# A change to a kernel

A Trainium2 kernel in Tile for eight cores. Each change is traced through the code before it is run; then its result is given, and at the end why.

## The inputs

From the reference program:

~~~python
D_MODEL = 1024
BATCH = 1
SEQ = 512
DEPTH = 2
D_MIX = D_MODEL
D_S5 = D_MIX // 2
S5_GROUP = 16
S5_GROUPS = D_S5 // S5_GROUP
S5_STATE = 64
DT_MIN = 0.001
DT_MAX = 0.1
D_GLA = D_MIX - D_S5
GLA_HEADS = 4
GLA_DV = D_GLA // GLA_HEADS
GLA_DK = GLA_DV // 2
GLA_KDIM = GLA_HEADS * GLA_DK
GLA_GATE_RANK = 16
GLA_GATE_NORM = 16.0
GLA_CHUNK = 64
D_IN = D_S5 + 2 * GLA_KDIM + 2 * D_GLA + GLA_GATE_RANK
D_FF = 256 * (-(-(8 * D_MODEL) // (3 * 256)))
EPS = 1e-6
kernel_name = "hymba_s5_gla_hybrid_trunk"
_drawn_inputs = setup_float32
def setup_float32(seed: int = 0) -> dict:
    key = jax.random.key(0)
    ks = jax.random.split(key, 22)
    n_idx = jnp.arange(S5_STATE, dtype=jnp.float32)
    lam_im = jnp.broadcast_to(jnp.pi * n_idx, (DEPTH, S5_GROUPS, S5_STATE))
    return {
        'x': _normal(ks[0], (BATCH, SEQ, D_MODEL), 1.0),
        'norm_mix': 1.0 + _normal(ks[1], (DEPTH, D_MODEL), 0.02),
        'w_in': _normal(ks[2], (DEPTH, D_MODEL, D_IN), D_MODEL ** -0.5),
        's5_lam_re': -0.5 + _normal(ks[3], (DEPTH, S5_GROUPS, S5_STATE), 0.01),
        's5_lam_im': lam_im + _normal(ks[4], (DEPTH, S5_GROUPS, S5_STATE), 0.01),
        's5_b_re': _normal(ks[5], (DEPTH, S5_GROUPS, S5_STATE, S5_GROUP), (2 * S5_GROUP) ** -0.5),
        's5_b_im': _normal(ks[6], (DEPTH, S5_GROUPS, S5_STATE, S5_GROUP), (2 * S5_GROUP) ** -0.5),
        's5_c_re': _normal(ks[7], (DEPTH, S5_GROUPS, S5_GROUP, S5_STATE), S5_STATE ** -0.5),
        's5_c_im': _normal(ks[8], (DEPTH, S5_GROUPS, S5_GROUP, S5_STATE), S5_STATE ** -0.5),
        's5_d': _normal(ks[9], (DEPTH, D_S5), 1.0),
        's5_log_step': jax.random.uniform(ks[10], (DEPTH, S5_GROUPS), jnp.float32,
                                          minval=math.log(DT_MIN), maxval=math.log(DT_MAX)),
        's5_w_glu': _normal(ks[11], (DEPTH, D_S5, D_S5), D_S5 ** -0.5),
        's5_b_glu': _normal(ks[12], (DEPTH, D_S5), 0.02),
        's5_out_norm': 1.0 + _normal(ks[13], (DEPTH, D_S5), 0.02),
        'gla_w_gate': _normal(ks[14], (DEPTH, GLA_GATE_RANK, GLA_KDIM), GLA_GATE_RANK ** -0.5),
        'gla_b_gate': _normal(ks[15], (DEPTH, GLA_KDIM), 0.1),
        'gla_out_norm': 1.0 + _normal(ks[16], (DEPTH, D_GLA), 0.02),
        'w_out': _normal(ks[17], (DEPTH, D_MIX, D_MODEL), D_MIX ** -0.5),
        'norm_ffn': 1.0 + _normal(ks[18], (DEPTH, D_MODEL), 0.02),
        'w_ffn_in': _normal(ks[19], (DEPTH, D_MODEL, 2 * D_FF), D_MODEL ** -0.5),
        'w_ffn_out': _normal(ks[20], (DEPTH, D_FF, D_MODEL), D_FF ** -0.5),
        'norm_final': 1.0 + _normal(ks[21], (D_MODEL,), 0.02),
    }
def setup_float32(seed=0):
    import zlib
    import numpy as np
    out = dict(_drawn_inputs(seed))
    spreads = {}
    factors = {'s5_lam_re': 8.0,
     's5_b_glu': 7.353,
     's5_out_norm': 3.119,
     'gla_out_norm': 5.718,
     'norm_ffn': 3.112,
     'norm_final': 2.749}
    for name, (base, spread) in spreads.items():
        noise = np.random.default_rng([zlib.crc32(name.encode()), seed]).standard_normal(out[name].shape)
        drawn = base * np.exp(spread * noise) if base else spread * noise
        out[name] = __import__('jax').numpy.asarray(drawn.astype(out[name].dtype))
    for name, factor in factors.items():
        out[name] = (out[name] * factor).astype(out[name].dtype)
    return out
def setup_inputs():
    return {k: jnp.asarray(v).astype(jnp.bfloat16) for k, v in setup_float32(0).items()}
~~~

## The kernel

This version passes the check below. Parts that the changes do not touch are left out, as marked.

~~~python
import heapq
import math
from concourse import mybir
import concourse.bass as bass
from concourse.masks import make_identity
A = mybir.ActivationFunctionType
O = mybir.AluOpType
BF = mybir.dt.bfloat16
F32 = mybir.dt.float32
GROUPS = [list(range(8))]
NL = 2
NH = 2
TB = 512 // NH
TR = TB // 8
L = 8
NC = TB // L
NP = TB // 128
FFT = [(0, 128), (128, 128), (256, 96)]
EPS = 1e-6
START = {"PE": 10.4, "DVE": 10.45, "ACT": 11.1, "POOL": 9.7}
HT_A, HT_B, S5_0 = 11.5, 13.6, 10.6
ACTSET = "natural_log_exp_and_others"
def input_shard_spec():
    ax = ("core_a", "core_b", "hbm")
    return {
        "s5_lam_re": (None, ax, None),
        "s5_lam_im": (None, ax, None),
# ... lines 28 to 37 left out
class Ev:
    def __init__(self):
        self.t, self.waiters = None, []
class Join:
    def __init__(self, *gens):
        self.gens = gens
class Node:
    def __init__(self, gen, parent, bias):
        self.gen, self.parent, self.bias, self.left, self.t = gen, parent, bias, 0, 0.0
NOWAIT = "nowait"
LAT = 0.15
class Order:
    def __init__(self):
        self.free = {}
        self.ready = self.end = 0.0
        self.evs = []
        self.heap, self.n = [], 0
    def note(self, eng, cost, lat=LAT):
        st = max(self.ready, self.free.get(eng, 0.0))
        self.free[eng] = st + cost
        self.last = st + cost
        self.end = max(self.end, st + cost + lat)
    def push(self, node, t):
        node.t = t
        self.n += 1
        heapq.heappush(self.heap, (t + node.bias, self.n, node))
    def set(self, ev):
        self.evs.append(ev)
    def run(self, *gens):
        for bias, g in gens:
            self.push(Node(g, None, bias), 0.0)
        while self.heap:
            _, _, node = heapq.heappop(self.heap)
            self.ready = self.end = self.last = node.t
            try:
                y = next(node.gen)
                done = False
            except StopIteration:
                y, done = None, True
            for ev in self.evs:
                ev.t = self.end
                for wnode in ev.waiters:
                    self.push(wnode, max(wnode.t, ev.t))
            self.evs = []
            if done:
                p = node.parent
                if p is not None:
                    p.left -= 1
                    p.t = max(p.t, self.end)
                    if p.left == 0:
                        self.push(p, p.t)
            elif isinstance(y, Join):
                node.left, node.t = len(y.gens), self.end
                for g in y.gens:
                    self.push(Node(g, node, node.bias), self.end)
            elif isinstance(y, Ev):
                if y.t is None:
                    node.t = self.end
                    y.waiters.append(node)
                else:
                    self.push(node, max(self.end, y.t))
            elif y is NOWAIT:
                self.push(node, self.last)
            else:
                self.push(node, self.end + (y or 0.0))
class Eng:
    def __init__(self, eng, name, order):
        self.eng, self.name, self.order, self.inst = eng, name, order, None
    def cost(self, fn, out, a, k):
        n = 1
        for d in out.shape[1:]:
            n *= d
        if self.name == "PE":
            return max(0.027, n * 0.6e-3), 0.22
        if self.name == "ACT":
            return 0.07 + n * 0.84e-3 + (0.09 if "bias" in k else 0.0), LAT
        if self.name == "POOL":
            return 0.26 + n * 1.25e-3, LAT
        aps = [out] + [x for x in a[1:] if hasattr(x, "dtype")]
        wide = any(x.dtype == F32 for x in aps)
        f = 2.0 if "scan" in fn else 1.0 if wide or "scalar_tensor" in fn else 0.5
        return (0.13 if "scalar_tensor" in fn else 0.068) + n * 1.04e-3 * f, LAT
    def __getattr__(self, name):
        fn = getattr(self.eng, name)
        def call(*a, **k):
            self.inst = fn(*a, **k)
            out = a[0] if a else k["out"]
            c, lat = self.cost(name, out, a, k)
            self.order.note(self.name, c, lat)
            return self.inst
        return call
class K:
    def __init__(self, tc, ins, out):
        self.tc, self.nc, self.ins, self.out = tc, tc.nc, ins, out
        nc = self.nc
        self.o = Order()
        self.v = Eng(nc.vector, "DVE", self.o)
        self.pe = Eng(nc.tensor, "PE", self.o)
        self.ac = Eng(nc.scalar, "ACT", self.o)
        self.po = Eng(nc.gpsimd, "POOL", self.o)
        self.slots, self.slotw = {}, {}
    def psum(self, shape, dt, kind, h):
        tag = f"{kind}_{h}"
        big = kind == "big"
        self.slots.setdefault(tag, 2 if big else 1)
        while not self.slots[tag]:
            ev = Ev()
            self.slotw.setdefault(tag, []).append(ev)
            yield ev
        self.slots[tag] -= 1
        return (self.pb if big else self.ps).tile(shape, dt, name=tag, tag=tag)
    def free(self, kind, h):
        tag = f"{kind}_{h}"
        self.slots[tag] += 1
        if self.slotw.get(tag):
            self.o.set(self.slotw[tag].pop(0))
    def act(self, out, in_, func, **kw):
        return self.ac.activation(out, in_, func, **kw)
    def f(self, shape, name):
        return self.w.tile(shape, F32, name=name)[:]
    def after(self, inst, anchor):
        self.tc.add_manual_dep(inst.ins, anchor.ins.name,
                               mybir.DependencyInfo(mybir.DependencyClass.Sync, mybir.DependencyReason.DATA), reason="pace")
    def small(self, eng, name, shape, src, dt=BF):
        t = self.w.tile(shape, dt, name=name)
        eng.dma_start(out=t[:], in_=src)
        return t
    def loads_first(self):
        nc, ins, w = self.nc, self.ins, self.w
# ... lines 167 to 170 left out
        self.xrow = [w.tile([TR, 1024], BF, name=f"xrow{h}") for h in range(NH)]
        for h in range(NH):
            sp.dma_start(out=self.xrow[h][:], in_=ins["x"][0, bass.ds(pid * TR + h * TB, TR), :])
        self.win = [w.tile([128, 8, 336], BF, name=f"win{l}") for l in range(NL)]
        self.wglu = [w.tile([128, 4, 512], BF, name=f"wglu{l}") for l in range(NL)]
        self.wffo = [w.tile([128, 3, 1024], BF, name=f"wffo{l}") for l in range(NL)]
# ... lines 177 to 181 left out
    def loads_pool(self):
        ins, po = self.ins, self.nc.gpsimd
        self.bpar = [self.small(po, f"b{n}", [128, NL * 2, 16], ins[f"s5_b_{n}"].rearrange("l (j g) p h -> (g p) (l j) h", j=2)) for n in ("re", "im")]
        self.cnat = [self.small(po, f"c{n}nat", [128, 64], ins[f"s5_c_{n}"].rearrange("l g h p -> (l g h) p")) for n in ("re", "im")]
    def loads_second(self):
        ins, w, sp = self.ins, self.w, self.nc.sync
        small = self.small
        for _ in self.load_win(0):
            pass
        self.grow = w.tile([24, 128], BF, name="grow")
        sp.dma_start(out=self.grow[0:16], in_=ins["norm_ffn"].rearrange("l (k p) -> (l k) p", p=128))
        sp.dma_start(out=self.grow[16:24], in_=ins["norm_final"].rearrange("(k p) -> k p", p=128))
        self.wgate = w.tile([80, NL, 64], BF, name="wgate")
# ... lines 195 to 197 left out
        self.bglu = w.tile([1, NL, 512], BF, name="bglu")
# ... lines 199 to 201 left out
    def load_win(self, l):
# ... lines 203 to 212 left out
        ):
            s = src[:, :, 2048:2064] if off is None else src[:, :, bass.ds(off, n)]
            yield self.nc.sync.dma_start(out=self.win[l][:, :, dst:dst + n], in_=s)
    def load_glu(self, l):
        yield self.nc.sync.dma_start(out=self.wglu[l][:], in_=self.ins["s5_w_glu"][l].rearrange("(p g) n -> p g n", g=4))
    def load_out(self, l):
        self.wout.append(self.w.tile([128, 8, 1024], BF, name="wout"))
        for z in (1, 0):
            src = self.ins["w_out"][l, z * 512:(z + 1) * 512].rearrange("(p g) n -> p g n", g=4)
            for q in range(2):
                yield self.nc.sync.dma_start(out=self.wout[l][:, 4 * z + 2 * q:4 * z + 2 * q + 2, :], in_=src[:, 2 * q:2 * q + 2])
    def load_ffi(self, l):
        self.wffi.append(self.w.tile([128, 8, 704], BF, name="wffi"))
        src = self.ins["w_ffn_in"][l].rearrange("(k p) n -> p k n", p=128)
        for q in range(2):
            for z in range(2):
                yield self.nc.sync.dma_start(out=self.wffi[l][:, 4 * q:4 * q + 4, z * 352:(z + 1) * 352],
                                             in_=src[:, 4 * q:4 * q + 4, bass.ds(self.pid * 352 + z * 2816, 352)])
    def load_ffo(self, l):
        for kt, (m0, mn) in enumerate(FFT):
            yield self.nc.sync.dma_start(out=self.wffo[l][0:mn, kt, :], in_=self.ins["w_ffn_out"][l, m0:m0 + mn, :])
    def paced(self, loads, cost, gap):
        for i in loads:
            if self.v.inst is not None:
                self.after(i, self.v.inst)
            o = self.o
            o.ready += 2.0
            o.note("DMA", cost, 0.0)
            o.end = max(o.last - 2.0, o.ready - 2.0)
            yield gap
    def loader(self):
        yield self.evHT[1]
        yield from self.paced(self.load_glu(0), 1.6, 0.0)
        yield from self.paced(self.load_out(0), 1.6, 0.0)
        yield from self.paced(self.load_ffi(0), 1.1, 0.4)
        yield from self.paced(self.load_ffo(0), 0.7, 0.4)
        yield from self.paced(self.load_win(1), 0.75, 1.0)
        yield from self.paced(self.load_glu(1), 1.6, 2.0)
        yield from self.paced(self.load_ffo(1), 0.7, 1.5)
        yield self.evrows
        yield from self.paced(self.load_out(1), 1.6, 2.0)
        yield self.evffn
        yield from self.paced(self.load_ffi(1), 1.1, 1.5)
    def consts(self):
# ... lines 257 to 259 left out
        self.ident = w.tile([128, 128], BF, name="ident")
        make_identity(nc, self.ident[:])
        NK = L + 1 + NC + 1
        self.kvec = w.tile([128, NK], F32, name="kvec")
        g.iota(self.kvec[:, 0:L + 1], pattern=[[1, L + 1]], base=0, channel_multiplier=0, allow_small_or_imprecise_dtypes=True)
        g.iota(self.kvec[:, L + 1:NK], pattern=[[L, NC + 1]], base=0, channel_multiplier=0, allow_small_or_imprecise_dtypes=True)
        self.loads_pool()
        self.ones = w.tile([128, 128], BF, name="ones")
        v.memset(self.ones[:], 1.0)
        self.epsc = w.tile([128, 1], F32, name="epsc")
        v.memset(self.epsc[:], EPS)
        self.lnq = w.tile([128, 1], F32, name="lnq")
        v.memset(self.lnq[:], math.log(0.125))
        Ep = w.tile([128, 2, 2, L, 64], BF, name="Ep")
        Bp = w.tile([128, 2, 2, 64], BF, name="Bp")
        Hps = [w.tile([128, 2, 2, L + 1, 64], BF, name=f"Hp{l}") for l in range(NL)]
# ... lines 276 to 279 left out
        self.rst = w.tile([64, TB], F32, name="rst")
        self.hones = w.tile([128, 128], BF, name="hones")
        self.maskf = w.tile([128, 128], F32, name="maskf")
        self.mask = w.tile([128, NP, 128], mybir.dt.uint16, name="mask")
        self.scm = [w.tile([128, NP, 128], BF, name=f"scm{h}") for h in range(NH)]
        self.vpad = [w.tile([128, NP, 2, 64], BF, name=f"vpad{h}") for h in range(NH)]
        self.V = {(l, h): w.tile([128, 4, NC + 1], F32, name=f"V{l}{h}") for l in range(NL) for h in range(NH)}
        self.PdX = {(l, h): w.tile([64, 64, 2 * NP + 1], F32, name=f"PdX{l}{h}") for l in range(NL) for h in range(NH)}
        self.dec = [w.tile([64, 64, 2 * NP + 1], F32, name=f"dec{h}") for h in range(NH)]
# ... lines 289 to 306 left out
    def consts_last(self):
        g = self.nc.gpsimd
        g.memset(self.rst[:], 1.0)
        g.memset(self.rst[:].rearrange("p (c t) -> p c t", t=64)[:, :, 0:1], 0.0)
        for h in range(NH):
            g.memset(self.scm[h][:], 0.0)
            g.memset(self.vpad[h][:], 0.0)
    def now(self, gen):
        try:
            next(gen)
        except StopIteration as e:
            return e.value
        raise RuntimeError("would wait")
    def startup(self):
        nc, w, f = self.nc, self.w, self.f
        v, pe, ac, po = self.v, self.pe, self.ac, self.po
        J = NL * 2
        K1, NK = L + 1, L + 1 + NC + 1
        kv_ = self.kvec
        lst = w.tile([128, NL, 2], BF, name="lst")
# ... lines 327 to 341 left out
        def x_in(h):
            pt = self.now(self.psum([128, 8, TR], BF, "y2", h))
            for k in range(8):
                pe.transpose(pt[:, k, :], self.xrow[h][:, k * 128:(k + 1) * 128], self.ident[0:TR, 0:TR])
            x0 = w.tile([128, 8, TR], F32, name=f"x0{h}")
            v.tensor_copy(x0[:], pt[:])
            self.free("y2", h)
            self.x[h] = x0
        def x_sq(h):
            sqx[h] = w.tile([128, 8, TR], BF, name=f"sqx{h}")
            v.tensor_tensor(sqx[h][:], self.x[h][:], self.x[h][:], O.mult)
        def x_sum(h):
            pss = self.now(self.psum([128, TR], F32, "y1", h))
            for i in range(8):
                pe.matmul(pss[:], lhsT=self.ones[:], rhs=sqx[h][:, i, :], start=(i == 0), stop=(i == 7))
            r = rx[h] = w.tile([128, TR], F32, name=f"rsx{h}")
            self.act(r[:], pss[:], A.Ln, scale=1.0 / 1024, bias=self.epsc[:])
            self.free("y1", h)
            self.act(r[:], r[:], A.Exp, scale=-0.5)
        def x_gain(h):
            xgx[h] = w.tile([128, 8, TR], F32, name=f"xgx{h}")
            po.tensor_tensor(xgx[h][:], self.x[h][:], self.normmix[:, 0].unsqueeze(2).broadcast_to([128, 8, TR]), O.mult)
        def x_out(h):
            ho = w.tile([128, 8, TR], BF, name=f"hox{h}")
            v.tensor_tensor(ho[:], xgx[h][:], rx[h][:].unsqueeze(1).broadcast_to([128, 8, TR]), O.mult)
            HT = self.wk.tile([128, 8, 8, TR], BF, name=f"b4_{h}", bufs=2)
            self.gather(HT[:].rearrange("p r k t -> p r (k t)"), ho[:].rearrange("p k t -> p (k t)"), f"s{h}", 1.46, repeat="R p f -> S p R f")
            self.HT[h] = HT
# ... lines 370 to 372 left out
        M, TW = 12582912.0, 6.283185
        def angles(nm, k0, k1):
            n = k1 - k0
            ph = f([128, 2, J, n], f"s_ph{nm}")
            rn = f([128, 2, J, n], f"s_rn{nm}")
            v.tensor_tensor(ph[:, 0], th.unsqueeze(2).broadcast_to([128, J, n]), kv_[:, k0:k1].unsqueeze(1).broadcast_to([128, J, n]), O.mult)
            v.tensor_scalar(ph[:, 1], ph[:, 0], 0.25, None, O.add)
            v.tensor_scalar(rn, ph, M, M, O.add, O.subtract)
            v.tensor_tensor(ph, ph, rn, O.subtract)
            self.act(ph, ph, A.Sin, scale=TW)
            return ph[:, 0], ph[:, 1]
# ... lines 384 to 420 left out
        def bc(a, n):
            return a.unsqueeze(2).broadcast_to([128, J, n])
        BB = f([128, 2, J, 16], "s_BB")
# ... lines 424 to 434 left out
        for n in range(2):
            cd = w.tile([128, 2, 64], BF, name=f"cdup{n}")
# ... lines 437 to 449 left out
        def part(ri):
            eng = (v, po)[ri]
            yield from self.s5_e(0, ri, eng)
            yield Join(self.s5_g(0, ri), self.s5_h(0, ri, eng))
# ... lines 454 to 469 left out
    def s5_mod(self):
# ... lines 471 to 482 left out
        for l in range(NL):
# ... lines 484 to 486 left out
            self.act(b, self.bgate[:, l:l + 1], A.Copy, scale=-1.0)
            self.bg.append((a, b))
    def cmul(self, eng, dst, l, nk, X, Y, nX, nY, ri, rev=False):
        Ar, Ai = self.pw[0:2]
# ... lines 491 to 494 left out
        p1 = self.w.tile([128, 2, L + 1, 16], F32, name="cm1", bufs=2)
        p2 = self.w.tile([128, 2, L + 1, 16], F32, name="cm2", bufs=2)
        x, y = (X, Y) if ri == 0 else (nY, nX)
        eng.tensor_tensor(p1[:, :, 0:nk], a_r, x[:, js].unsqueeze(2).broadcast_to(shp), O.mult)
        yield NOWAIT
        eng.tensor_tensor(p2[:, :, 0:nk], a_i, y[:, js].unsqueeze(2).broadcast_to(shp), O.mult)
        yield NOWAIT
        for g2 in range(2):
            rows = slice(64 * g2, 64 * g2 + 64)
            for j in range(2):
                c0 = (2 * j + g2) * 16
                d = dst[rows, j, ri, 0:nk, c0:c0 + 16]
                eng.tensor_tensor(d[:, ::-1, :] if rev else d, p1[rows, j, 0:nk], p2[rows, j, 0:nk],
                                  O.subtract if ri == 0 else O.add)
                yield NOWAIT
    def s5_bp(self, l):
        BB, Bp = self.pw[2], self.pads[l][2]
        for j in range(2):
            for g2 in range(2):
                rows = slice(64 * g2, 64 * g2 + 64)
                c0 = (2 * j + g2) * 16
                self.ac.copy(Bp[rows, j, :, c0:c0 + 16], BB[rows, :, 2 * l + j, :])
    def s5_e(self, l, ri, eng):
        BB, E = self.pw[2], self.pads[l][1]
        yield from self.cmul(eng, E, l, L, BB[:, 0], BB[:, 1], BB[:, 0], BB[:, 1], ri, rev=True)
    def s5_h(self, l, ri, eng):
        cT, ncT = self.cw
        yield from self.cmul(eng, self.pads[l][0], l, L + 1, cT[:, 0], cT[:, 1], ncT[:, 0], ncT[:, 1], ri)
    def s5_g(self, l, ri):
        Ep = self.pads[l][1]
        pt = yield from self.psum([128, 2, L // 2, 128], BF, "big", 1)
        for j in range(2):
            for s4 in range(L // 2):
                self.pe.transpose(pt[:, j, s4, :], Ep[:, j, ri, 2 * s4:2 * s4 + 2, :].rearrange("p s c -> p (s c)"), self.ident[:])
        yield
        for j in range(2):
            (self.ac.copy if j == 0 else self.v.tensor_copy)(self.G[l][:, j, ri], pt[:, j])
        self.free("big", 1)
        self.gleft[l] -= 1
        if self.gleft[l] == 0:
            self.o.set(self.evG[l])
        yield
    def s5_kl(self, l):
        w, v = self.w, self.v
        Hp, Ep, Bp = self.pads[l]
        pk = yield from self.psum([64, L, 64], F32, "y2", 1)
        n = 0
        for j in range(2):
            for ri in range(2):
                self.pe.matmul(pk[:], lhsT=Bp[:, j, ri, :], rhs=Hp[:, j, ri, 0:L, :], start=(n == 0), stop=(n == 3))
                n += 1
        yield
        KL = w.tile([64, L, 64], BF, name=f"KL{l}")
        self.ac.copy(KL[:, 1:], pk[:, 1:])
        dc = self.f([64, 1], f"s_dc{l}")
        v.tensor_copy(dc, self.dcol[:, l:l + 1])
        v.scalar_tensor_tensor(KL[:, 0, :], self.ident[0:64, 0:64], dc, pk[:, 0, :], O.mult, O.add)
        self.free("y2", 1)
        self.H.append(Hp)
        self.KL.append(KL)
        self.o.set(self.evK[l])
        yield
    def free_p1(self, h):
        self.p1left[h] -= 1
        if self.p1left[h] == 0:
            self.free("big", h)
    def rstd(self, sq, n, nt, ones, h, nm, T=TR):
        nc = self.nc
        pss = yield from self.psum([128, T], F32, "y1", h)
        for i in range(nt):
            self.pe.matmul(pss[:], lhsT=ones[:], rhs=sq[:, i, :], start=(i == 0), stop=(i == nt - 1))
        yield
        r = self.wk.tile([128, T], F32, name=f"rs_{nm}{h}")
        self.act(r[:], pss[:], A.Ln, scale=1.0 / n, bias=self.epsc[:])
        self.free("y1", h)
        self.act(r[:], r[:], A.Exp, scale=-0.5)
        yield
        return r
    def sigmoid_of(self, out, x, shape, nm):
        t = self.wk.tile(shape, F32, name=f"sg_{nm}")
        self.act(t[:], x, A.Exp, scale=-1.0)
        yield
        self.act(t[:], t[:], A.Ln, bias=1.0)
        yield
        self.act(out, t[:], A.Exp, scale=-1.0)
        yield
    def gather(self, out_ap, in_ap, stream, cost, rearrange=None, repeat=None, sizes=None):
        tc = self.tc
        with tc.collective(replica_groups=GROUPS, shared_outs=[out_ap], sems=1, stream=stream) as cc:
            (recv,) = cc.sems
            inc = cc.remote_dma_broadcast_einops(out_ap, in_ap, remote_sem=recv, rearrange=rearrange, repeat=repeat, sizes=sizes)
            cc.wait_inc(recv, inc, acquire=[out_ap])
        self.o.ready += 0.5
        self.o.note("DMA", cost, 0.35)
    def norm_send(self, h, gain):
        nc, v = self.nc, self.v
        x = self.x[h]
        sq = self.wk.tile([128, 8, TR], BF, name=f"sq{h}")
        self.act(sq[:], x[:], A.Square)
        xg = self.wk.tile([128, 8, TR], F32, name=f"xg{h}")
        self.po.tensor_tensor(xg[:], x[:], gain.unsqueeze(2).broadcast_to([128, 8, TR]), O.mult)
        yield 0.0 if h < 0 else -0.35
        r = yield from self.rstd(sq, 1024, 8, self.ones, h, "n")
        ho = self.wk.tile([128, 8, TR], BF, name=f"ho{h}")
        v.tensor_tensor(ho[:], xg[:], r[:].unsqueeze(1).broadcast_to([128, 8, TR]), O.mult)
        yield
        return ho
    def norm_ag(self, h, gain):
        ho = yield from self.norm_send(h, gain)
        HT = self.wk.tile([128, 8, 8, TR], BF, name=f"b4_{h}", bufs=2)
        self.gather(HT[:].rearrange("p r k t -> p r (k t)"), ho[:].rearrange("p k t -> p (k t)"), f"s{h}", 1.46,
                    repeat="R p f -> S p R f")
        self.HT[h] = HT
        yield
    def mixer(self, l, h):
        nc, pb = self.nc, self.pb
        W = self.win[l]
        HT = self.HT[h]
        p1 = yield from self.psum([128, 2, TB], F32, "big", h)
        p2 = yield from self.psum([128, 2, TB], F32, "big", h)
        pq, pug, pkv = p1[:, 0], p1[:, 1], p2[:, 0]
        def proj(p, c0, m):
            for k in range(8):
                self.pe.matmul(p[0:m].rearrange("p (r t) -> p r t", r=8), lhsT=W[:, k, c0:c0 + m], rhs=HT[:, :, k, :],
                                 start=(k == 0), stop=(k == 7))
        evq, evu, evk = Ev(), Ev(), Ev()
        def pe_in():
            for p, c0, m, ev in ((pq, 0, 80, evq), (pug, 80, 128, evu), (pkv, 208, 128, evk)):
                proj(p, c0, m)
                self.o.set(ev)
                yield NOWAIT
        ymg = self.wk.tile([64, 8, 2, TR], BF, name=f"ymg{h}")
        self.p1left = self.p1left or {}
        self.p1left[h] = 2
        mix = self.wk.tile([128, 8, TR], BF, name=f"mix{h}")
        evy, evg = Ev(), Ev()
        def br_gla():
            yield from self.mix_gla(l, h, pq, p2, evq, evk)
            yield from self.rows_gla(l, h, mix, evg)
        def br_s5():
            yield from self.mix_s5(l, h, pug, ymg, evu, evy)
            yield from self.rows_s5(l, h, mix)
        def br_gate():
            yield evy
            yield from self.rows_gate(l, h, evg)
        yield Join(pe_in(), br_gla(), br_s5(), br_gate())
        yield from self.rows(l, h, mix)
    def mix_s5(self, l, h, pug, ymg, ev, evy):
        nc, v, wk, ps = self.nc, self.v, self.wk, self.ps
        yield ev
        uT = wk.tile([128, TB], BF, name=f"uT{h}")
        v.tensor_copy(uT[0:64], pug[0:64])
# ... lines 647 to 650 left out
        yield
        yield self.evG[l]
        u2 = uT[:].rearrange("p (c s) -> p c s", s=L)
        uv = u2[0:64]
# ... lines 655 to 661 left out
        py = yield from self.psum([64, TB], F32, "y2", h)
        yv = py[:].rearrange("p (c s) -> p c s", s=L)
        for k in range(L):
            self.pe.matmul(yv[:, :, k:], lhsT=self.KL[l][:, k, :], rhs=uv[:, :, 0:L - k], start=(k == 0), stop=False,
                             skip_group_check=True)
        yield
        V = self.V[l, h]
# ... lines 669 to 673 left out
        t1 = wk.tile([128, 2, 2, NC + 1], F32, name=f"m1{h}")
        t2 = wk.tile([128, 2, 2, NC + 1], F32, name=f"m2{h}")
# ... lines 676 to 682 left out
        Wt = wk.tile([128, 2, 2, NC + 1], F32, name=f"Wt{h}")
# ... lines 684 to 689 left out
        X = wk.tile([128, 2, 2, NC + 1], BF, name=f"X{h}")
# ... lines 691 to 707 left out
        yr = wk.tile([128, 4, 2, TR], BF, name=f"yr{h}")
# ... lines 709 to 713 left out
    def mix_gla(self, l, h, pq, p2, evq, evk):
# ... lines 715 to 717 left out
        gl = wk.tile([80, TB], BF, name=f"gl{h}")
# ... lines 719 to 723 left out
        zc = wk.tile([64, TB], F32, name=f"zc{h}")
# ... lines 725 to 729 left out
        kvn = wk.tile([128, TB], BF, name=f"kvn{h}")
        self.ac.copy(kvn[64:128], pkv[64:128])
        yield
        nl = wk.tile([64, TB], F32, name=f"nl{h}")
        v.scalar_tensor_tensor(nl[:], pg, nbg, zc[:], O.subtract, O.max, reverse0=True)
        cum = wk.tile([64, TB], F32, name=f"cum{h}")
        v.tensor_tensor_scan(cum[:], self.rst[:], nl[:], 0.0, O.mult, O.add)
        yield
        eq = wk.tile([64, TB], F32, name=f"eq{h}")
        ek = wk.tile([64, TB], F32, name=f"ek{h}")
        dec = self.dec[h]
        self.act(ek[:], cum[:], A.Exp, scale=1.0 / 16)
        self.act(eq[:], cum[:], A.Exp, scale=-1.0 / 16, bias=self.lnq[0:64])
        self.act(dec[:, :, 1:], cum[:].rearrange("p (c t) -> p c t", t=64)[:, :, 63].unsqueeze(1).broadcast_to([64, 64, 2 * NP]),
                 A.Exp, scale=-1.0 / 16)
        yield
        qd = wk.tile([64, TB], BF, name=f"qd{h}")
        v.tensor_tensor(kvn[0:64], pkv[0:64], ek[:], O.mult)
        self.free("big", h)
        yield
        pT = yield from self.psum([128, NP, 128], BF, "y1", h)
# ... lines 751 to 754 left out
        yield
        psc = yield from self.psum([128, NP, 128], F32, "big", h)
        for i in range(NP):
            self.pe.matmul(psc[:, i, :], lhsT=kvn[0:64, i * 128:(i + 1) * 128], rhs=qd[:, i * 128:(i + 1) * 128],
                             start=True, stop=True)
        kvT = wk.tile([128, NP, 128], BF, name=f"kvT{h}")
        self.ac.copy(kvT[:], pT[:])
        vpad = self.vpad[h]
        v.tensor_copy(vpad[0:64, :, 0, :], pT[0:64, :, 64:128])
        v.tensor_copy(vpad[64:128, :, 1, :], pT[64:128, :, 64:128])
        self.free("y1", h)
        yield
        scm = self.scm[h]
        v.copy_predicated(scm[:], self.mask[:], psc[:])
        self.free("big", h)
        pP = yield from self.psum([64, 2 * NP, 64], F32, "y1", h)
        for i in range(NP):
            self.pe.matmul(pP[:, 2 * i:2 * i + 2, :], lhsT=kvT[:, i, 0:64], rhs=vpad[:, i], start=True, stop=True)
        yield
        po = yield from self.psum([64, TB], F32, "big", h)
        for i in range(NP):
            self.pe.matmul(po[:, i * 128:(i + 1) * 128], lhsT=kvT[:, i, 64:128], rhs=scm[:, i, :], start=(i == 0), stop=False,
                             skip_group_check=True)
        NS = 2 * NP + 1
        PdX = self.PdX[l, h]
        v.tensor_tensor(PdX[:, :, 1:].rearrange("p v c -> p c v"), pP[:], dec[:, :, 1:].rearrange("p v c -> p c v"), O.mult)
        self.free("y1", h)
        yield
        yield self.evS[l, h]
        SX = wk.tile([64, 64, NS], BF, name=f"SX{h}")
        v.tensor_tensor_scan(SX[:].rearrange("p v c -> p (v c)"), dec[:].rearrange("p v c -> p (v c)"),
                             PdX[:].rearrange("p v c -> p (v c)"), 0.0, O.mult, O.add)
        yield
        for c in range(2 * NP):
            self.pe.matmul(po[:, c * 64:(c + 1) * 64], lhsT=SX[:, :, c], rhs=qd[:, c * 64:(c + 1) * 64],
                             start=False, stop=(c == 2 * NP - 1), skip_group_check=True)
        if h + 1 < NH:
            self.po.tensor_copy(self.PdX[l, h + 1][:, :, 0:1], SX[:, :, NS - 1:])
            self.o.set(self.evS[l, h + 1])
            self.o.end = self.o.last - 0.2
        yield
        og = wk.tile([64, 8, TR], BF, name=f"og{h}")
        self.ac.copy(og[:].rearrange("p s t -> p (s t)"), po[:])
        self.free("big", h)
        yield
        ogr = wk.tile([128, 4, TR], BF, name=f"ogr{h}")
        self.gather(ogr[:], og[:], f"s{h}", 0.1, rearrange="R (h g) S f -> S (R h) g f", sizes=dict(h=16))
        self.ogr[h] = ogr
        yield
    def rows_s5(self, l, h, mix):
# ... lines 805 to 808 left out
        y2 = wk.tile(shp, F32, name=f"y2{h}")
        v.scalar_tensor_tensor(y2[:], yr, c * 0.044715, yr, O.mult, O.mult)
        yield
        v.scalar_tensor_tensor(y2[:], y2[:], c, yr, O.add, O.mult)
        yield
        v.tensor_scalar(y2[:], y2[:], -40.0, None, O.max)
        yield
        sg = wk.tile(shp, BF, name=f"sgy{h}")
        yield from self.sigmoid_of(sg[:], y2[:], shp, f"a{h}")
        yg = wk.tile(shp, BF, name=f"yg{h}")
# ... lines 819 to 821 left out
        for m in range(4):
            for g in range(4):
                self.pe.matmul(pgl[:, m, :], lhsT=self.wglu[l][:, g, m::4], rhs=yg[:, g, :], start=(g == 0), stop=False)
            self.pe.matmul(pgl[:, m, :], lhsT=self.bglu[0:1, l, m::4], rhs=self.ones[0:1, 0:TR], start=False, stop=True)
        yield
        gc = wk.tile(shp, F32, name=f"gc{h}")
        v.tensor_scalar(gc[:], pgl[:], -40.0, None, O.max)
        self.free("y2", h)
        yield
        sg2 = wk.tile(shp, BF, name=f"sgu{h}")
        yield from self.sigmoid_of(sg2[:], gc[:], shp, f"b{h}")
        ya = wk.tile(shp, BF, name=f"ya{h}")
        v.tensor_tensor(ya[:], yg[:], sg2[:], O.mult)
        yield
        sq = wk.tile(shp, BF, name=f"sqy{h}")
        v.tensor_tensor(sq[:], ya[:], ya[:], O.mult)
        yb = wk.tile(shp, BF, name=f"yb{h}")
# ... lines 839 to 850 left out
    def rows_gate(self, l, h, evg):
        wk, po = self.wk, self.po
        shp = [128, 4, TR]
        gcl = wk.tile(shp, BF, name=f"gcl{h}")
        po.tensor_scalar(gcl[:], self.yr[h][:, :, 1, :], -40.0, None, O.max)
        yield
        sg3 = wk.tile(shp, BF, name=f"sgg{h}")
        yield from self.sigmoid_of(sg3[:], gcl[:], shp, f"c{h}")
        gg = wk.tile(shp, F32, name=f"gg{h}")
        po.tensor_tensor(gg[:], gcl[:], sg3[:], O.mult)
        po.tensor_tensor(gg[:], gg[:], self.ggla[:, l].unsqueeze(2).broadcast_to(shp), O.mult)
        self.gg[h] = gg
        self.o.set(evg)
        yield
    def rows_gla(self, l, h, mix, evg):
# ... lines 866 to 868 left out
        sqo = wk.tile(shp, BF, name=f"sqo{h}")
# ... lines 870 to 872 left out
        oa = wk.tile(shp, F32, name=f"oa{h}")
# ... lines 874 to 877 left out
    def rows(self, l, h, mix):
        v, wk = self.v, self.wk
        pw = self.pw_[h]
        for k in range(4, 8):
            for m in range(8):
                self.pe.matmul(pw[:, m, :], lhsT=self.wout[l][:, k, m * 128:(m + 1) * 128], rhs=mix[:, k, :],
                                 start=False, stop=(k == 7 and m == 7), skip_group_check=True)
        yield
        x2 = wk.tile([128, 8, TR], F32, name=f"xb{h}")
        v.tensor_tensor(x2[:], self.x[h][:], pw[:], O.add)
        self.free("y2", h)
        self.x[h] = x2
        yield
    def ffn(self, l, h):
        nc, v, wk, ps, pb = self.nc, self.v, self.wk, self.ps, self.pb
        W = self.wffi[l]
        HT = self.HT[h]
        hs = []
        def tile_in(m0, mn):
            p = yield from self.psum([128, 2, TB], F32, "big", h)
            for z in range(2):
                for k in range(8):
                    self.pe.matmul(p[0:mn, z].rearrange("p (r t) -> p r t", r=8),
                                     lhsT=W[:, k, z * 352 + m0:z * 352 + m0 + mn], rhs=HT[:, :, k, :],
                                     start=(k == 0), stop=(k == 7))
            return p
        def silu(p, m0, mn):
            m = m0 // 128
            gc = wk.tile([128, TB], BF, name=f"fgc{h}", bufs=2)
            v.tensor_scalar(gc[0:mn], p[0:mn, 0], -40.0, None, O.max)
            yield
            t = wk.tile([128, TB], F32, name=f"ft{h}", bufs=2)
            s = wk.tile([128, TB], BF, name=f"fs{h}", bufs=2)
            self.act(t[0:mn], gc[0:mn], A.Exp, scale=-1.0)
            yield
            self.act(t[0:mn], t[0:mn], A.Ln, bias=1.0)
            yield
            self.act(s[0:mn], t[0:mn], A.Exp, scale=-1.0)
            yield
            v.tensor_tensor(s[0:mn], s[0:mn], gc[0:mn], O.mult)
            yield
            hh = wk.tile([128, TB], BF, name=f"fh{m}{h}")
            v.tensor_tensor(hh[0:mn], s[0:mn], p[0:mn, 1], O.mult)
            self.free("big", h)
            hs.append((hh, m, mn))
            yield
        def pe_in():
            for m0, mn in FFT:
                p = yield from tile_in(m0, mn)
                jobs.append((p, m0, mn))
                self.o.set(evs[m0 // 128])
                yield NOWAIT
        def post(n):
            yield evs[n]
            yield from silu(*jobs[n])
        jobs, evs = [], [Ev() for _ in FFT]
        yield Join(pe_in(), post(0), post(1), post(2))
        msg = wk.tile([128, 8, 8, TR], BF, name=f"b4_{h}", bufs=2)
        outs, evo = [], [Ev() for _ in range(4)]
        def pe_out():
            for b in range(4):
                p = yield from self.psum([128, 2, TB], F32, "big", h)
                for z in range(2):
                    m = 2 * b + z
                    for hh, kt, mn in hs:
                        self.pe.matmul(p[:, z], lhsT=self.wffo[l][0:mn, kt, m * 128:(m + 1) * 128], rhs=hh[0:mn],
                                       start=(kt == 0), stop=(kt == 2))
                outs.append(p)
                self.o.set(evo[b])
                yield NOWAIT
        def evac():
            for b in range(4):
                yield evo[b]
                p = outs[b]
                o = msg[:, :, 2 * b:2 * b + 2, :].rearrange("p s m t -> p m s t")
                i = p[:].rearrange("p m (s t) -> p m s t", s=8)
                if b % 2 == 0:
                    self.ac.copy(o, i)
                else:
                    v.tensor_copy(o, i)
                self.free("big", h)
                yield 0.0 if b == 3 else NOWAIT
        yield Join(pe_out(), evac())
        rcv = wk.tile([128, 8, 8, TR], BF, name=f"b4_{h}", bufs=2)
# ... lines 962 to 968 left out
        x2 = wk.tile([128, 8, TR], F32, name=f"xa{h}")
        v.tensor_tensor(x2[:], self.x[h][:], pr[:], O.add)
        self.free("y2", h)
        self.x[h] = x2
        yield
    def final(self, h):
        nc, v, wk, ps = self.nc, self.v, self.wk, self.ps
        ho = yield from self.norm_send(h, self.normfin)
        J = 128 // TR
# ... lines 978 to 982 left out
        on = wk.tile([128, 1024 // J], BF, name=f"on{h}")
        v.tensor_copy(on[:], pt[:].rearrange("p k d -> p (k d)"))
        self.free("y2", h)
        yield
        ov = wk.tile([128, 8, 1024 // J], BF, name=f"b4_{h}", bufs=2)
        self.gather(ov[:], on[:], f"s{h}", 1.46, repeat="R p f -> S p R f")
        dst = self.out[0, h * TB:(h + 1) * TB, :].rearrange("(r t) (j d) -> j t r d", r=8, j=J)
        for j in range(J):
            eng = nc.sync if j % 2 == 0 else nc.scalar
            eng.dma_start(out=dst[j], in_=ov[j * TR:(j + 1) * TR])
    def block(self, h):
        for l in range(NL):
            yield from self.mixer(l, h)
            if h == NH - 1 and l == 0:
                self.o.set(self.evrows)
                yield NOWAIT
            yield from self.norm_ag(h, self.normffn[:, l])
            yield from self.ffn(l, h)
            if h == NH - 1 and l == 0:
                self.o.set(self.evffn)
                yield NOWAIT
            if l + 1 < NL:
                yield from self.norm_ag(h, self.normmix[:, l + 1])
            else:
                yield from self.final(h)
    def s5_weights(self):
        for l in range(NL):
            self.G.append(self.w.tile([128, 2, 2, L // 2, 128], BF, name=f"G{l}"))
        yield S5_0
        yield from self.s5_first()
        po = self.po
        for l in range(1, NL):
            po.memset(self.pads[l][0][:], 0.0)
            yield
            for ri in range(2):
                yield from self.s5_e(l, ri, po)
            for ri in range(2):
                yield from self.s5_h(l, ri, po)
            self.s5_bp(l)
            yield self.evrows
            for ri in range(2):
                yield from self.s5_g(l, ri)
            yield from self.s5_kl(l)
    def stream(self, h):
        yield self.evHT[h]
        yield from self.block(h)
    def run(self):
        nc, tc = self.nc, self.tc
        E = mybir.EngineType
        self.G, self.H, self.KL, self.evG, self.evK = [], [], [], [Ev() for _ in range(NL)], [Ev() for _ in range(NL)]
        self.p1left, self.gleft = None, [2] * NL
        self.evV = {(l, h): Ev() for l in range(NL) for h in range(NH)}
        self.evS = {(l, h): Ev() for l in range(NL) for h in range(NH)}
        for l in range(NL):
            self.evV[l, 0].t = self.evS[l, 0].t = 0.0
        self.HT, self.evHT, self.evrows, self.evffn = [None] * NH, [Ev() for _ in range(NH)], Ev(), Ev()
        self.yr, self.ogr, self.gg, self.pw_ = [None] * NH, [None] * NH, [None] * NH, [None] * NH
        o = self.o
        with tc.sbuf_pool(name="w", bufs=1) as self.w, tc.sbuf_pool(name="wk", bufs=1) as self.wk, \
                tc.psum_pool(name="pb", bufs=2) as self.pb, tc.psum_pool(name="ps", bufs=1) as self.ps:
            nc.scalar.preload_act_table_set(ACTSET)
            self.loads_first()
            self.consts()
            self.loads_second()
            self.consts_late()
            with tc.manual_schedule(engines={E.PE, E.DVE, E.Activation, E.Pool}):
                self.startup()
                o.evs = []
                o.free = dict(START)
                for ev, t in ((self.evHT[0], HT_A), (self.evHT[1], HT_B)):
                    ev.t = t
                o.run((0, self.stream(0)), (0, self.stream(1)), (0, self.s5_weights()), (0, self.loader()))
def kernel(tc, ins, outs):
    K(tc, ins, outs[0]).run()
~~~

## The check

Each version is built for the chip and then run in the instruction-level simulator with its race detector on. The run must end, and the outputs must be finite and agree with the reference within bounds. A version can fail by a data race, a semaphore race, a deadlock, NaN or inf, wrong values, a read of memory that it has not written, or a refusal by the build. The simulator fills memory that was never written with NaN and refuses most reads of bytes that still belong to an earlier tile. Tile gives a tile its slot at its first write; tiles of one tag take their slots in the order in which the code first writes them, while other ready work may be reordered; a deadlock over slots is found when the kernel is built.

## Change 1, to the kernel above

~~~diff
--- before.py
+++ after.py
@@ -42,64 +42,88 @@
     def __init__(self, *gens):
         self.gens = gens
 class Node:
-    def __init__(self, gen, parent, bias):
-        self.gen, self.parent, self.bias, self.left, self.t = gen, parent, bias, 0, 0.0
+    def __init__(self, gen, parent, prio, t, lazy=False):
+        self.gen, self.parent, self.prio, self.left, self.t, self.lazy = gen, parent, prio, 0, t, lazy
+        self.ops, self.y, self.done = None, None, False
 NOWAIT = "nowait"
 LAT = 0.15
 class Order:
     def __init__(self):
         self.free = {}
-        self.ready = self.end = 0.0
+        self.ready = self.end = self.last = 0.0
         self.evs = []
-        self.heap, self.n = [], 0
+        self.nodes = []
+        self.cur = None
     def note(self, eng, cost, lat=LAT):
         st = max(self.ready, self.free.get(eng, 0.0))
         self.free[eng] = st + cost
         self.last = st + cost
         self.end = max(self.end, st + cost + lat)
-    def push(self, node, t):
-        node.t = t
-        self.n += 1
-        heapq.heappush(self.heap, (t + node.bias, self.n, node))
+    def do(self, fn, eng=None):
+        if self.cur is None:
+            fn()
+        else:
+            self.cur.append((eng, fn))
     def set(self, ev):
-        self.evs.append(ev)
+        self.do(lambda: self.evs.append(ev))
+    def add(self, node):
+        self.nodes.append(node)
+        if not node.lazy:
+            self.collect(node)
+    def collect(self, node):
+        self.cur = node.ops = []
+        try:
+            node.y = next(node.gen)
+        except StopIteration:
+            node.y, node.done = None, True
+        self.cur = None
+    def start(self, node):
+        if node.ops:
+            for eng, _ in node.ops:
+                if eng is not None:
+                    return max(node.t, self.free.get(eng, 0.0))
+        return node.t
     def run(self, *gens):
-        for bias, g in gens:
-            self.push(Node(g, None, bias), 0.0)
-        while self.heap:
-            _, _, node = heapq.heappop(self.heap)
+        for prio, lazy, g in gens:
+            self.add(Node(g, None, prio, 0.0, lazy))
+        while self.nodes:
+            node = min(self.nodes, key=lambda n: (self.start(n), n.prio))
+            self.nodes.remove(node)
+            if node.lazy:
+                self.ready = node.t
+                self.collect(node)
             self.ready = self.end = self.last = node.t
-            try:
-                y = next(node.gen)
-                done = False
-            except StopIteration:
-                y, done = None, True
+            for _, fn in node.ops:
+                fn()
             for ev in self.evs:
                 ev.t = self.end
-                for wnode in ev.waiters:
-                    self.push(wnode, max(wnode.t, ev.t))
+                for w in ev.waiters:
+                    w.t = max(w.t, ev.t)
+                    self.add(w)
             self.evs = []
-            if done:
+            y = node.y
+            if node.done:
                 p = node.parent
                 if p is not None:
                     p.left -= 1
                     p.t = max(p.t, self.end)
                     if p.left == 0:
-                        self.push(p, p.t)
+                        self.add(p)
             elif isinstance(y, Join):
                 node.left, node.t = len(y.gens), self.end
-                for g in y.gens:
-                    self.push(Node(g, node, node.bias), self.end)
+                end = self.end
+                for i, g in enumerate(y.gens):
+                    self.add(Node(g, node, node.prio + 0.01 * i, end))
             elif isinstance(y, Ev):
+                node.t = self.end
                 if y.t is None:
-                    node.t = self.end
                     y.waiters.append(node)
                 else:
-                    self.push(node, max(self.end, y.t))
-            elif y is NOWAIT:
-                self.push(node, self.last)
+                    node.t = max(node.t, y.t)
+                    self.add(node)
             else:
-                self.push(node, self.end + (y or 0.0))
+                node.t = self.last if y is NOWAIT else self.end + (y or 0.0)
+                self.add(node)
 class Eng:
     def __init__(self, eng, name, order):
         self.eng, self.name, self.order, self.inst = eng, name, order, None
@@ -108,7 +132,7 @@
         for d in out.shape[1:]:
             n *= d
         if self.name == "PE":
-            return max(0.027, n * 0.6e-3), 0.22
+            return max(0.03, n * 0.56e-3), 0.22
         if self.name == "ACT":
             return 0.07 + n * 0.84e-3 + (0.09 if "bias" in k else 0.0), LAT
         if self.name == "POOL":
@@ -120,11 +144,12 @@
     def __getattr__(self, name):
         fn = getattr(self.eng, name)
         def call(*a, **k):
-            self.inst = fn(*a, **k)
             out = a[0] if a else k["out"]
             c, lat = self.cost(name, out, a, k)
-            self.order.note(self.name, c, lat)
-            return self.inst
+            def go():
+                self.inst = fn(*a, **k)
+                self.order.note(self.name, c, lat)
+            self.order.do(go, self.name)
         return call
 class K:
     def __init__(self, tc, ins, out):
@@ -148,9 +173,11 @@
         return (self.pb if big else self.ps).tile(shape, dt, name=tag, tag=tag)
     def free(self, kind, h):
         tag = f"{kind}_{h}"
-        self.slots[tag] += 1
-        if self.slotw.get(tag):
-            self.o.set(self.slotw[tag].pop(0))
+        def go():
+            self.slots[tag] += 1
+            if self.slotw.get(tag):
+                self.o.evs.append(self.slotw[tag].pop(0))
+        self.o.do(go)
     def act(self, out, in_, func, **kw):
         return self.ac.activation(out, in_, func, **kw)
     def f(self, shape, name):
@@ -235,10 +262,12 @@
         for i in loads:
             if self.v.inst is not None:
                 self.after(i, self.v.inst)
-            o = self.o
-            o.ready += 2.0
-            o.note("DMA", cost, 0.0)
-            o.end = max(o.last - 2.0, o.ready - 2.0)
+            def go():
+                o = self.o
+                o.ready += 2.0
+                o.note("DMA", cost, 0.0)
+                o.end = max(o.last - 2.0, o.ready - 2.0)
+            self.o.do(go)
             yield gap
     def loader(self):
         yield self.evHT[1]
@@ -530,9 +559,11 @@
         for j in range(2):
             (self.ac.copy if j == 0 else self.v.tensor_copy)(self.G[l][:, j, ri], pt[:, j])
         self.free("big", 1)
-        self.gleft[l] -= 1
-        if self.gleft[l] == 0:
-            self.o.set(self.evG[l])
+        def go():
+            self.gleft[l] -= 1
+            if self.gleft[l] == 0:
+                self.o.evs.append(self.evG[l])
+        self.o.do(go)
         yield
     def s5_kl(self, l):
         w, v = self.w, self.v
@@ -555,9 +586,11 @@
         self.o.set(self.evK[l])
         yield
     def free_p1(self, h):
-        self.p1left[h] -= 1
-        if self.p1left[h] == 0:
-            self.free("big", h)
+        def go():
+            self.p1left[h] -= 1
+            if self.p1left[h] == 0:
+                self.free("big", h)
+        self.o.do(go)
     def rstd(self, sq, n, nt, ones, h, nm, T=TR):
         nc = self.nc
         pss = yield from self.psum([128, T], F32, "y1", h)
@@ -580,12 +613,15 @@
         yield
     def gather(self, out_ap, in_ap, stream, cost, rearrange=None, repeat=None, sizes=None):
         tc = self.tc
-        with tc.collective(replica_groups=GROUPS, shared_outs=[out_ap], sems=1, stream=stream) as cc:
-            (recv,) = cc.sems
-            inc = cc.remote_dma_broadcast_einops(out_ap, in_ap, remote_sem=recv, rearrange=rearrange, repeat=repeat, sizes=sizes)
-            cc.wait_inc(recv, inc, acquire=[out_ap])
-        self.o.ready += 0.5
-        self.o.note("DMA", cost, 0.35)
+        def go():
+            with tc.collective(replica_groups=GROUPS, shared_outs=[out_ap], sems=1, stream=stream) as cc:
+                (recv,) = cc.sems
+                inc = cc.remote_dma_broadcast_einops(out_ap, in_ap, remote_sem=recv, rearrange=rearrange, repeat=repeat, sizes=sizes)
+                cc.wait_inc(recv, inc, acquire=[out_ap])
+            self.o.note("POOL", 0.1, 0.0)
+            self.o.ready = self.o.last + 0.75
+            self.o.note("DMA", cost, 0.4)
+        self.o.do(go, "POOL")
     def norm_send(self, h, gain):
         nc, v = self.nc, self.v
         x = self.x[h]
@@ -617,10 +653,12 @@
             for k in range(8):
                 self.pe.matmul(p[0:m].rearrange("p (r t) -> p r t", r=8), lhsT=W[:, k, c0:c0 + m], rhs=HT[:, :, k, :],
                                  start=(k == 0), stop=(k == 7))
+                if k == 3:
+                    yield NOWAIT
         evq, evu, evk = Ev(), Ev(), Ev()
         def pe_in():
             for p, c0, m, ev in ((pq, 0, 80, evq), (pug, 80, 128, evu), (pkv, 208, 128, evk)):
-                proj(p, c0, m)
+                yield from proj(p, c0, m)
                 self.o.set(ev)
                 yield NOWAIT
         ymg = self.wk.tile([64, 8, 2, TR], BF, name=f"ymg{h}")
@@ -791,7 +829,6 @@
         if h + 1 < NH:
             self.po.tensor_copy(self.PdX[l, h + 1][:, :, 0:1], SX[:, :, NS - 1:])
             self.o.set(self.evS[l, h + 1])
-            self.o.end = self.o.last - 0.2
         yield
         og = wk.tile([64, 8, TR], BF, name=f"og{h}")
         self.ac.copy(og[:].rearrange("p s t -> p (s t)"), po[:])
@@ -900,6 +937,8 @@
                     self.pe.matmul(p[0:mn, z].rearrange("p (r t) -> p r t", r=8),
                                      lhsT=W[:, k, z * 352 + m0:z * 352 + m0 + mn], rhs=HT[:, :, k, :],
                                      start=(k == 0), stop=(k == 7))
+                    if k % 4 == 3 and (k, z) != (7, 1):
+                        yield NOWAIT
             return p
         def silu(p, m0, mn):
             m = m0 // 128
@@ -1051,6 +1090,6 @@
                 o.free = dict(START)
                 for ev, t in ((self.evHT[0], HT_A), (self.evHT[1], HT_B)):
                     ev.t = t
-                o.run((0, self.stream(0)), (0, self.stream(1)), (0, self.s5_weights()), (0, self.loader()))
+                o.run((0, False, self.stream(0)), (1, False, self.stream(1)), (2, False, self.s5_weights()), (3, True, self.loader()))
 def kernel(tc, ins, outs):
     K(tc, ins, outs[0]).run()
~~~

### Trace

**Step 1. Hunks, in order.**
- `Node`/`Order`: the heap gives way to a list of nodes. `do` queues closures into `self.cur` while a segment is collected, and `run` executes them when the node is picked. `lazy` delays collection.
- PE cost constants: model only.
- `Eng.call`: the instruction is made in `go`, queued by `order.do`, and nothing is returned.
- `free`, `s5_g`'s count, `free_p1`: bookkeeping deferred. This concerns tags `big_h`, `y1_h`, `y2_h`.
- `paced`: the model note is deferred.
- `gather`: the whole collective is deferred. It touches `HT`, `yr`, `ogr`, `rcv`, `ov` and the `recv` semaphore.
- `proj`, `tile_in`: new `yield NOWAIT` inside accumulation groups in `big_h` banks.
- `mix_gla`: one model line removed.
- `run`: priorities 0, 1, 2, 3; only the loader is lazy.

**Step 2. Is startup affected?** `startup` runs before `o.run`, with `cur` None, so `do` calls `fn()` at once. `now(self.psum(...))` and `free` keep their old order there. `self.last` is initialised in `__init__`, so `gather`'s `self.o.last` exists. Settled by `if self.cur is None: fn()`.

**Step 3. PSUM slot counting.** `psum` tests and decrements `slots[tag]` at collection; `free` increments at execution.
- Take `big_0` with 2 slots. Mixer p1 takes it to 1 and p2 to 0. `free_p1`'s `go` runs during execution, where `collect` has reset `cur` to None, so the nested `self.free` runs directly and the count rises only after the reader has been emitted. The count is conservative.
- Can a wakeup be lost? If the event fires before the node is registered as a waiter, `y.t` is already set, and the node is re-added by `node.t = max(node.t, y.t); self.add(node)`. If another node took the slot first, `while not self.slots[tag]` waits again.

No lost wakeup.

**Step 4. Split groups in `proj`.** `p1` is [128, 2, 256] fp32, 2048 bytes, which is one bank. pq, pug and pkv each run k=0..3, yield, then k=4..7. The Trainium skill's PSUM page says that a second `first_mm` in an open bank and quadrant makes the first group's later matmuls overwrite. `mix_gla` receives `p2` whole, so its gate product `pg` may share pkv's bank (its lines are left out). Could such a matmul fall between pkv k=3 and k=4?
- `pe_in` is child 0 of the Join and br_gla is child 1, with prio +0.01.
- After a NOWAIT, `pe_in.t = last`, which is at most PE's free time, so its start is exactly `free["PE"]`.
- A br_gla segment whose first operation is on PE starts no earlier, and the tie goes to `pe_in` by `(self.start(n), n.prio)`.

So with a PE-first segment all six pieces of `pe_in` come first. Whether the hidden segment begins on PE is not printed, so this remains unproved rather than a finding.

**Step 5. Split groups in `tile_in`.** The yields come after (z,k) = (0,3), (0,7), (1,3). z=0 has stopped before z=1 starts in the same bank, and other streams' matmuls use other tags. `p` is returned after (1,7), and only then does `jobs.append` run, with the event set at execution.

`hs.append` happens at collection. The three `silu` chains pass the same stages with equal free sizes. A chain that entered a stage earlier has the smaller `t`, and ties go by 0.01·i, so the order stays 0, 1, 2 and `start=(kt == 0)` is issued first.

**Step 6. Python state set at collection.** `self.HT[h] = HT` and `self.x[h] = x2` are read only by later segments of the same stream, which are collected after the current one has executed. `G` is appended when `s5_weights` is first collected, before any stream passes `evHT`. Each of these carries a tile handle, and the instructions on it are queued in segment order.

**Step 7. Which instructions bypass the queue?** Deferral lives in `Eng.__getattr__` and `gather`. A call on raw `nc.*` still executes during collection, ahead of every queued closure of its segment. The printed raw calls inside the run are these.
- The loader's `self.nc.sync.dma_start`. It is lazy, so collection happens immediately before execution. The destinations are weight tiles written by that very DMA, and `self.after(i, self.v.inst)` then reads the latest executed DVE instruction. In order.
- `final`'s output DMAs. `nc` there is `self.nc`, and `eng = nc.sync if j % 2 == 0 else nc.scalar`, not `self.ac`. These are raw.

**Step 8. The last segment of `final`, by hand.** TR = 32, J = 4. After `self.free("y2", h)` and `yield`, the node is re-added. Streams have lazy False, so `add` calls `collect` at once:
1. `ov = wk.tile([128, 8, 256], BF, name="b4_0", bufs=2)`: no slot yet, since a slot comes with the first write.
2. `self.gather(ov[:], on[:], ...)`: `self.o.do(go, "POOL")` finds `cur` a list and appends. No remote DMA and no `cc.wait_inc` is emitted.
3. j=0: `nc.sync.dma_start(out=dst[0], in_=ov[0:32])` is emitted now. j=1 goes on `nc.scalar` with `ov[32:64]`, then j=2, and j=3 reads `ov[96:128]`.
4. StopIteration; the node is done, with `ops = [("POOL", go)]`.

Only when `run` picks the node does `go` emit the gather that writes `ov`.

So the four reads of `ov` precede its only writer in the traced program. Could the dependency tracker still put the gather first? Tracking goes by access history in emission order. At the read that history holds no writer, so no read-after-write edge exists, and the gather would at most wait behind the reads. Could `ov` have been written under that name earlier? `HT`, `msg` and `rcv` share the tag `b4_h`, but each is a different tile; `ov` is fresh. The DMA therefore reads a tile that has no written bytes and no slot, or a slot whose bytes are an earlier tile's. This holds for h=0 and h=1 on every schedule, because `collect` always precedes `fn()`.

**Step 9. Other gathers.** In `norm_ag`, `ho` is queued and executed in an earlier segment; then the gather is queued, then `yield`. `HT`'s readers are wrapped PE calls in later segments. `ogr` also has a `yield` after its gather; its readers are partly left out. The `rcv` lines in `ffn` are left out. Only `final` is seen reading through a raw engine.

**Step 10. Weighing.** Step 4's concern depends on unseen lines. Step 8's fault is certain from printed lines: the output DMAs are emitted before the gather that fills `ov`. The forecast is a failure as a read of never-written memory, or of memory still an earlier tile's. A refusal while building would be the nearest alternative form of the same fault.

Verdict before the run: it reads memory that it has not written, or goes out of bounds (chance of passing: 4 in 100).

### Result

The version read memory that it had not written, or went out of bounds.

~~~text
concourse.bass_interp.WorkerFailure: Worker process crashed during simulation: 1 (exit code 1), 2 (exit code 1), 3 (exit code 1), 4 (exit code 1), 5 (exit code 1), 6 (exit code 1), 7 (exit code 1), 8 (exit code 1)
Worker 1 raised RuntimeError: Attempt to read data for sbuf tensor b4_0_2418 (id: 377) accessed memory that's uninitialized
(The other workers' errors are in this exception's `raised`, and on stderr.)
~~~

## Trying a fix

Steps 7 and 8 found this fault. The message's tensor b4_0_2418 is likely `ov` of `final(0)`, whose tile name is `b4_0`. The repair must execute the gather's `go` before the raw output DMAs; a `yield` between them does so.

~~~diff
--- before.py
+++ after.py
@@ -1026,4 +1026,5 @@
         ov = wk.tile([128, 8, 1024 // J], BF, name=f"b4_{h}", bufs=2)
         self.gather(ov[:], on[:], f"s{h}", 1.46, repeat="R p f -> S p R f")
+        yield
         dst = self.out[0, h * TB:(h + 1) * TB, :].rearrange("(r t) (j d) -> j t r d", r=8, j=J)
         for j in range(J):
~~~

`run` executes the queued `go` and only then calls `add`, which collects the rest of `final`. The DMAs thus follow the writer of `ov` at once, as in the passing kernel, for both streams, with no new tile or count. The risk is a second fault hidden by the first: a left-out raw call behind a queued write, or a gate product falling into pkv's split group. The printed tie-breaking speaks against the latter. Chance of passing: 86 in 100.

The patched version passed the check.

The patched version passed. This confirms that the output DMAs had to be emitted after the gather, and the `yield` cures that order with the deferral of `gather` kept. It adds no order beyond that of the kernel before the change. The printed code shows no other place to mend. The run does not show which DMA the message meant, nor test other schedules, and the patched version was not run on a chip.

## Why change 1 failed

The deciding rule comes from the code: queued calls follow every unqueued call of the same segment. In addition, `acquire=[out_ap]` orders only this core's later accesses, so DMAs emitted earlier get no wait. Before the change `gather` emitted its collective at once, ahead of the DMAs.

The output of a chip would be wrong too (not run): nothing makes the output DMAs wait for the gather, so they would copy bytes that it had not delivered.

The trace in hindsight. The forecast was right, for the real cause. Step 8 decided it by collecting the last segment of `final` by hand. Step 7 had set the question by separating raw `nc.*` calls from wrapped ones.

Step 4 left open whether a hidden matmul of `mix_gla` could enter pkv's split group. That rested on left-out lines. The patched version keeps those yields and its outputs agree with the reference, so no such overwrite showed in it. Step 9 left the `rcv` lines of `ffn` and the readers of `ogr` partly unseen. The patch touches neither and the patched version passes, so no fault of that kind showed there.

To carry over. When calls are changed from immediate to queued, list the calls that stay immediate in each segment between yields, and check each against the queued calls that stand above it in that segment: it must not read or write what such a call writes, nor write what such a call reads.
